# A change to a kernel

A Trainium2 kernel in raw Bass. Each change is traced through the code before it is run; then its result is given, and at the end why.

## The inputs

From the reference program:

~~~python
D_MODEL = 1024
BATCH = 1
SEQ = 256
DEPTH = 2
CTX_LEN = 256
GRID_W = 64
N_MIXERS = 2
N_MOD = 9
D_FF = 2816
S5_GROUP = 16
S5_GROUPS = D_MODEL // S5_GROUP
S5_STATE = 64
GDN_HEADS = 8
GDN_DK = D_MODEL // GDN_HEADS
GDN_DV = D_MODEL // GDN_HEADS
GDN_CONV = 5
GDN_CHUNK = 64
EPS = 1e-6
N_LAYERS_A = (DEPTH + 1) // 2
N_LAYERS_B = DEPTH // 2
kernel_name = "hybrid_s5_gdn_macaron_prefix_dit"
~~~

The reference program's inputs, by name, type and shape:

~~~text
x: float32 [1, 256, 1024]
c: float32 [1, 1024]
ctx: float32 [1, 256, 1024]
c_ctx: float32 [1024]
mod_w: float32 [2, 1024, 9216]
mod_b: float32 [2, 9216]
norm_g: float32 [2, 3, 1024]
ffn_w13: float32 [2, 2, 1024, 5632]
ffn_w2: float32 [2, 2, 2816, 1024]
s5_a_re: float32 [1, 2, 64, 64]
s5_a_im: float32 [1, 2, 64, 64]
s5_log_dt: float32 [1, 2, 64]
s5_b_re: float32 [1, 2, 64, 64, 16]
s5_b_im: float32 [1, 2, 64, 64, 16]
s5_c_re: float32 [1, 2, 64, 16, 64]
s5_c_im: float32 [1, 2, 64, 16, 64]
s5_d: float32 [1, 1024]
s5_glu_w: float32 [1, 1024, 2048]
s5_glu_b: float32 [1, 2048]
gdn_w_in: float32 [1, 1024, 4128]
gdn_conv_w: float32 [1, 5, 3072]
gdn_a_log: float32 [1, 2, 8]
gdn_dt_bias: float32 [1, 2, 8]
gdn_norm_g: float32 [1, 128]
gdn_w_out: float32 [1, 1024, 1024]
final_g: float32 [1024]
~~~

## The kernel

This version passes the check below. Parts that the changes do not touch are left out, as marked.

~~~python
from contextlib import ExitStack
import numpy as np
import concourse.bass as bass
from concourse import mybir
F32 = mybir.dt.float32
F32R = mybir.dt.float32r
ACT = mybir.ActivationFunctionType
ALU = mybir.AluOpType
P = 128
D = 1024
KT = D // P
CTX = 256
LAT = 256
T = CTX + LAT
# ... lines 15 to 20 left out
ROWS = LAT // GRID_W
BLK = 2048
# ... lines 23 to 25 left out
C16 = 16
L = 8
# ... lines 28 to 33 left out
H = 8
CH = 128
NCH = T // CH
SUB = CH // 2
# ... lines 38 to 40 left out
PHASES = [*ffn_phases(0), ("glu", KT, BLK), *ffn_phases(1), *ffn_phases(2), ("gdn", 2 * H, BLK), ("wo", KT // 2, BLK),
          *ffn_phases(3)]
BASE = {}
_at = 0
for _n, _b, _c in PHASES:
    BASE[_n] = _at
    _at += _b
BLOCKS = _at
COUNT = {n: b for n, b, _ in PHASES}
# ... lines 50 to 65 left out
NORMS = [(0, 0, 0, "ffn"), (0, 1, 0, "s5"), (0, 2, 0, "ffn"), (1, 0, 0, "ffn"), (1, 1, 0, "gdn"), (1, 2, CTX, "ffn")]
NORM_OF_FFN = [0, 2, 3, 5]
X_STAGE_OF_FFN = [0, 2, 3, 5]
X_UPDATES = [len(PARTS) * KT // 2 if k == "ffn" else KT // 2 for _, _, _, k in NORMS]
X_BEFORE = [sum(X_UPDATES[:m]) for m in range(len(NORMS) + 1)]
SUM_STEPS = 1 + 2 * (KT - 2)
PIECES = [(2 if c0 == 0 else 1) * KT for _, _, c0, _ in NORMS]
def pieces_before(m, of=("ffn", "s5", "gdn")):
# ... lines 74 to 79 left out
def program(nc, A, out):
    ctx = ExitStack()
    with ctx:
        def sem(name):
            return ctx.enter_context(nc.semaphore(name))
        def pair(name):
            return [sem(f"{name}{i}") for i in range(2)]
        def sb(name, shape, dt=F32, stack=None):
            return (stack or ctx).enter_context(nc.sbuf_tensor(name, shape, dt))
        x = sb("x", [P, KT, T])
        raw = sb("raw", [P, 2, BLK])
        whi = sb("whi", [P, 2, BLK], F32R)
        wlo = sb("wlo", [P, 2, BLK], F32R)
# ... lines 93 to 103 left out
        modb = sb("modb", [P, 2, NMOD * KT])
        early = ExitStack()
        m8 = sb("m8", [P, 64], F32, early)
# ... lines 107 to 114 stand in the diff
            return consts[:, CONSTS.index(name), :]
        ffn = ExitStack()
        hidh = sb("hidh", [P, PARTS[0][1], T], F32R, ffn)
# ... lines 118 to 124 left out
        hh = sb("hh", [P, KT, T], F32R, ffn)
        hl = sb("hl", [P, KT, T], F32R, ffn)
# ... lines 127 to 145 left out
        blk_done = pair("blk_done")
# ... lines 147 to 158 left out
        x_ready = pair("x_ready")
# ... lines 160 to 162 left out
        def mm3(pe, dst, slot, c, xh, xl, first, last):
            w_h, w_l = whi[:, slot, c:c + P], wlo[:, slot, c:c + P]
            pe.matmul(dst, w_h, xh, start=first, stop=False)
            pe.matmul(dst, w_h, xl, start=False, stop=False)
            return pe.matmul(dst, w_l, xh, start=False, stop=last)
        def mm3_pair(pe, dsts, slot, cs, xh, xl, first, last):
            for part_, moving in enumerate((xh, xl, xh)):
                of = wlo if part_ == 2 else whi
# ... lines 171 to 173 left out
        def load_halves(sp, name, s, use, blk):
            for half in range(2):
                c = slice(HALF * half, min(HALF * half + HALF, COLS[name]))
                sp.wait_ge(wlo_ready[half][s], 1 + use)
                sp.dma_start(raw[:, s, c], blk[:, c]).then_inc(raw_in[half][s], 16)
        def load_blocks(sp, name, first=0, end=None):
# ... lines 180 to 183 left out
        def weights_in(pe, half, s, use):
            pe.wait_ge(wlo_ready[half][s], 1 + use + 1)
        def split_hi(act, s, use):
            act.wait_ge(blk_done[s], 1 + use)
            for half in range(2):
                c = slice(HALF * half, HALF * half + HALF)
                act.wait_ge(raw_in[half][s], 16 * use + 16)
                act.activation(whi[:, s, c], raw[:, s, c], ACT.Copy).then_inc(whi_ready[half][s], 1)
        def split_lo(dve, s, use):
            for half in range(2):
                c = slice(HALF * half, HALF * half + HALF)
                dve.wait_ge(whi_ready[half][s], use + 1)
                dve.tensor_tensor(wlo[:, s, c], raw[:, s, c], whi[:, s, c].bitcast(F32), ALU.subtract)\
                    .then_inc(wlo_ready[half][s], 1)
        def blocks(eng, name, split, work, written_out=None):
            n, u0 = COUNT[name] // 2, BASE[name] // 2
            whole = n - (BASE[name] + COUNT[name] == BLOCKS)
            def one(i):
                split(eng, 1, u0 + i)
                work(i, 0)
                split(eng, 0, u0 + i + 1)
                work(i, 1)
            loop(eng, whole, written_out, one)
            if whole < n:
                split(eng, 1, u0 + n - 1)
                work(n - 1, 0)
                work(n - 1, 1)
# ... lines 211 to 230 left out
        def root_act(act, m):
            c0 = NORMS[m][2] if m < len(NORMS) else CTX
            if m:
                for q in range(2):
                    act.wait_ge(x_ready[q], 1 + X_BEFORE[m])
# ... lines 236 to 253 left out
        def norm_pe(pe, m):
# ... lines 255 to 259 left out
            pe.matmul(dst, const("mean"), tmp[:, KT - 1, c0:T], start=False, stop=True).then_inc(ss_ready, 1)
        def squares_pool(pool, m):
            c0 = NORMS[m][2] if m < len(NORMS) else CTX
            u0 = 1 + X_BEFORE[m] - KT // 2
            def updated(q, n):
                if m:
                    pool.wait_ge(x_ready[q], u0 + n)
# ... lines 267 to 273 left out
            with pool.Fori(0, KT // 2 - 1) as i:
                for q in range(2):
# ... lines 276 to 278 left out
                    pool.tensor_tensor(std[:, c0:T], std[:, c0:T], rstd[:, c0:T], ALU.add).then_inc(sum_step, 1)
                    pool.wait_ge(sum_step, SUM_STEPS * m + 4 * i + 2 * q + 3)
        def norm_dve(dve, m):
# ... lines 282 to 298 left out
            def low_part(k):
                for j, w in enumerate(hs):
# ... lines 301 to 303 left out
                    dve.scalar_tensor_tensor(
                        out=part(hl, k, w, turned), in0=part(tmp, k, w, False),
                        scalar=mods[:, layer, bass.ds(3 * n * KT + k, 1), w:w + 1].rearrange("p a b -> p (a b)"),
                        in1=part(hh, k, w, turned).bitcast(F32), op0=ALU.add, op1=ALU.subtract).then_inc(norm_done, 1)
# ... lines 308 to 316 left out
        def final_dve(dve):
            m = len(NORMS)
            dve.wait_ge(std_ready, m + 1)
            dve.reciprocal(rstd[:, CTX:T], std[:, CTX:T]).then_inc(rstd_ready, 1)
            dve.wait_ge(rstd_ready, m + 1)
            with dve.Fori(0, KT) as k:
                dve.scalar_tensor_tensor(
                    out=tmp[:, bass.ds(k, 1), CTX:T].rearrange("p a t -> p (a t)"),
                    in0=x[:, bass.ds(k, 1), CTX:T].rearrange("p a t -> p (a t)"), scalar=fg[:, bass.ds(k, 1)],
                    in1=rstd[:, CTX:T], op0=ALU.mult, op1=ALU.mult).then_inc(fin_ready, 1)
# ... lines 327 to 336 left out
        def ffn_pe(pe, f):
            c0, stage = NORMS[NORM_OF_FFN[f]][2], X_STAGE_OF_FFN[f]
            made = pieces_before(NORM_OF_FFN[f], ("ffn", "gdn"))
            for p, (t0, t1) in enumerate(PARTS):
# ... lines 341 to 343 left out
                def up(i):
                    for s in range(2):
# ... lines 346 to 356 left out
                        last.then_inc(blk_done[s], 1)
# ... lines 358 to 361 left out
                def down(i):
                    for s in range(2):
# ... lines 364 to 366 left out
                        for q in range(2):
                            pe.wait_ge(x_ready[q], 1 + X_BEFORE[stage] + KT // 2 * p + 2 * i + s)
# ... lines 369 to 379 left out
                            else:
                                last.then_inc(blk_done[s], 1)
# ... lines 382 to 389 left out
        def ffn_act(act, f):
            c0 = NORMS[NORM_OF_FFN[f]][2]
            for p, (t0, t1) in enumerate(PARTS):
# ... lines 393 to 398 left out
                def silu(i, s):
                    act.wait_ge(blk_done[s], 1 + BASE[a] // 2 + i + 1)
                    act.wait_ge(hid_ready[s], 1 + pairs + i)
                    act.activation(gt[:, s, c0:T], PS[:, s, c0:T], ACT.Silu).then_inc(sil_ready[s], 1)
                    if f == 0:
                        tables_act(act, BASE[a] + 2 * i + s)
# ... lines 405 to 413 left out
        def ffn_dve(dve, f):
            c0 = NORMS[NORM_OF_FFN[f]][2]
            layer, n_ = NORMS[NORM_OF_FFN[f]][0:2]
            for p, (t0, t1) in enumerate(PARTS):
# ... lines 418 to 427 left out
                def update(i, s):
                    if mods_where(f, p):
                        if hosts + 2 * i + s < KT:
                            mods_dve(dve, g, hosts + 2 * i + s)
                    elif g and (i, s) == ((0, 0) if hosts == KT else (1, 0)):
                        mods_take(dve, g)
                    if p == 0 and g and (i, s) == (0, 0):
                        dve.wait_ge(mods_ready, mods_done(layer, n_, 2))
                    dve.wait_ge(acc_even, KT // 2 * (len(PARTS) * f + p) + 2 * i + s + 1)
                    add_to_x(dve, layer, n_, 4 * i + 2 * s, c0, 4, None).then_inc(x_ready[0], 1)
                    dve.wait_ge(blk_done[s], 1 + BASE[b] // 2 + i + 1)
                    add_to_x(dve, layer, n_, 4 * i + 2 * s + 1, c0, 5, None).then_inc(x_ready[1], 1)
                    if f == 0:
                        tables_dve(dve, BASE[b] + 2 * i + s)
# ... lines 442 to 445 left out
        def add_to_x(dve, layer, n, dt, c0, bank, order):
            for w in halves(c0):
                xv, pv = x[:, bass.ds(dt, 1), cols(w)], PS[:, bank, cols(w)]
                if order == "sk":
                    xv = xv.rearrange("p a (k s) -> p (a s) k", s=L)
                    pv = None
                elif order == "turned":
                    xv = xv.rearrange("p a (r c) -> p (a r) c", r=ROWS)
                    pv = PS[:, bank, 0:LAT].rearrange("p (c r) -> p r c", r=ROWS)
# ... lines 455 to 525 left out
        def mods_derived(dve, g):
            vector = mods[:, :, :, :].rearrange("p l a w -> p (l a) w")[:, 16 * g:16 * g + 16, :]
            for h_ in range(2):
                layer, n, kind = vector_kind(2 * g + h_)
                one = vector[:, KT * h_:KT * h_ + KT, :]
# ... lines 531 to 787 left out
            step_dve(dve, dve.scalar_tensor_tensor(out=zs[:, L - 1, :], in0=const("m16")[:, 0:C16], scalar=sd[:, b:b + 1],
                                                   in1=zs[:, L - 1, :], op0=ALU.mult, op1=ALU.add))
# ... lines 790 to 800 left out
        def cx_pool(pool, b, r):
# ... lines 802 to 810 left out
            for d in range(2):
                pr, pi = (powers(b, i, d, 0, L + 1, d == 1) for i in range(2))
                first = channels(cf[:, :, (0, 2)[r], :], d, L + 1)
# ... lines 814 to 901 left out
        def load_y(sp, b):
            sp.dma_start(cxS[:, b % 2, :, :, :, :].rearrange("p r g n c -> p r (g n c)"), cxd[b].rearrange("r p g n c -> p r (g n c)")).then_inc(y5_in[b % 2], 16)
            for st in range(L):
                src = bass.AP(zd.tensor, zd.offset + b * P * ZW * C16 + (L - 1 - st) * C16,
                              [[ZW * C16, C16], [C16 * ZW * C16, 8], [1, P]])
                sp.dma_start(mS[C16 * st:C16 * st + C16, b % 2, :, :], src).then_inc(y5_in[b % 2], 16)
# ... lines 908 to 910 left out
        def s5_sp(sp):
            tables_stored(sp)
            for q in range(2):
                sp.wait_ge(x_ready[q], 1 + X_BEFORE[1])
            load_v(sp, 0)
            for part_, (k0, k1) in enumerate(S5_PARTS):
                sp.wait_ge(hh_ready, pieces_before(1) + 2 * k1)
                sp.dma_start(hd.rearrange("(k p) t -> p k t", p=P)[:, k0:k1, :],
                             hS[:, k0:k1, :, :].rearrange("p k s c -> p k (s c)")).then_inc(hd_out[part_], 16)
                load_e(sp, part_)
                sp.wait_ge(hd_out[part_], 16)
                for st in range(L):
                    src = bass.AP(hd.tensor, hd.offset + k0 * P * T + st * NK, [[T, C16], [C16 * T, 8 * (k1 - k0)], [1, NK]])
                    sp.dma_start(U[C16 * st:C16 * st + C16, 8 * k0:8 * k1, :], src).then_inc(u_in[part_], 16)
# ... lines 925 to 984 left out
        def s5_dve(dve):
# ... lines 986 to 1017 left out
            def glu(i, s):
                dt = 2 * i + s
                dve.wait_ge(sig_ready[s], i + 1)
                dve.scalar_tensor_tensor(out=gt[:, s, :], in0=PS[:, s, :], scalar=glub[:, 0, bass.ds(dt, 1)],
                                         in1=gt[:, s, :], op0=ALU.add, op1=ALU.mult).then_inc(glu_ready[s], 1)
# ... lines 1023 to 1029 left out
                last.then_inc(x_ready[s], 1)
# ... lines 1031 to 1054 left out
        def s5_act(act):
# ... lines 1056 to 1058 left out
            def high_part(k):
                act.wait_ge(gelu_ready, k + 1)
                act.activation(hh[:, k, :], hS[:, k, :, :].rearrange("p s c -> p (s c)"), ACT.Copy).then_inc(zh_ready, 1)
            def decays(b):
                if b >= 2:
                    act.wait_ge(g_ready, 2 * (b - 1))
                act.activation(mlS[:, b % 2, :, 1:NK], m8[:, 8 * b:8 * b + 8].unsqueeze(2).to_broadcast([P, 8, NK - 1]), ACT.Copy)\
                    .then_inc(ml_ready, 1)
# ... lines 1067 to 1069 left out
            for b in range(NB5):
# ... lines 1071 to 1076 left out
                act.activation(Yt[:, b % 2, :, :].rearrange("p (r g) k -> p r g k", g=2), y, ACT.Copy).then_inc(Yt_ready, 1)
                act.wait_ge(Yt_ready, b + 1)
                for st in range(L):
                    dst = bass.AP(yd.tensor, yd.offset + b * P * T + st * NK, [[T, C16], [C16 * T, 8], [1, NK]])
                    act.dma_start(dst, Yt[C16 * st:C16 * st + C16, b % 2, :, :]).then_inc(y_out[b % 2], 16)
# ... lines 1082 to 1091 left out
            def gate(i, s):
                act.wait_ge(blk_done[s], 1 + BASE["glu"] // 2 + i + 1)
                act.wait_ge(x_ready[s], 1 + X_BEFORE[1] + i)
                act.activation(gt[:, s, :], PS[:, 2 + s, :], ACT.Sigmoid, bias=glub[:, 1, bass.ds(2 * i + s, 1)]).then_inc(sig_ready[s], 1)
            blocks(act, "glu", split_hi, gate)
        def glu_pe(pe):
            with pe.Fori(0, KT // 2) as i:
                for s in range(2):
# ... lines 1100 to 1108 left out
                    last.then_inc(blk_done[s], 1)
        gst = ExitStack()
        pk = sb("pk", [P, 2, CTX + 4], F32, gst)
        pv = sb("pv", [P, 2, CTX + 4], F32, gst)
        pq = sb("pq", [P, 1, LAT + 4], F32, gst)
        ck = [sb(f"ck{i}", [P, 2, CTX], F32, gst) for i in range(2)]
        cq = [sb(f"cq{i}", [P, 1, LAT], F32, gst) for i in range(2)]
# ... lines 1116 to 1120 left out
        DTm = sb("DTm", [P, 2, NCH, CH], F32, gst)
        gcr = sb("gcr", [P, NCH * CH], F32R, gst)
        maskr = sb("maskr", [P, 2, CH], F32R, gst)
        eyer = sb("eyer", [P, CH], F32R, gst)
        selr = sb("selr", [P, 2 * H], F32R, gst)
        gcpad = sb("gcpad", [P, NCH, 32], F32, gst)
# ... lines 1127 to 1132 left out
        NT = sb("NT", [P, 2, NCH, CH], F32, gst)
# ... lines 1134 to 1141 left out
        S = sb("S", [P, 2, CH], F32, gst)
# ... lines 1143 to 1146 left out
        on = sb("on", [P, 2, CH], F32, gst)
        yt = sb("yt", [P, LAT], F32, gst)
        vec = sb("vec", [P, 7, NCH, 2, H], F32, gst)
# ... lines 1150 to 1152 left out
        gpar = sb("gpar", [P, 2, 2 * H], F32, gst)
        gng = sb("gng", [P, 1], F32, gst)
# ... lines 1155 to 1160 stand in the diff
               "ntT": 3, "nn": 3, "bt": 2, "bb": 2, "x0": 2, "xx": 2, "prod": 20, "eva": 12, "evd": 20, "RS": 6, "qS": 4, "r2": 6,
               "TV": 8, "vn": 8, "KV": 6, "AV": 4, "S": 6, "o1": 4, "oo": 4, "osum": 1, "oss": 2, "oroot": 2, "orec": 1, "on": 1,
               "oT": 1, "yt": 1, "yh": 1, "yl": 1}
        gs_ = {n: sem("g_" + n) for n in PER}
        gp_in = sem("gp_in")
        gstep = sem("gstep")
        gact = sem("gact")
# ... lines 1168 to 1173 stand in the diff
        def need(eng, name, h, n):
            eng.wait_ge(gs_[name], PER[name] * h + n)
        def told(ins, name):
            ins.then_inc(gs_[name], 1)
        ORDER = [(0, 1, 2, 3), (1, 0, 3, 2)]
        ACT_ROUNDS = [0, 1, 2, 4, 6, 8]
# ... lines 1180 to 1213 stand in the diff
            act.activation(gw[:, 2, :, :], gw[:, 1, :, :], ACT.Exp).then_inc(gact, 1)
            act.wait_ge(gstep, 3)
            act.activation(gw[:, 4, :, :], gw[:, 3, :, :], ACT.Ln).then_inc(gact, 1)
        def decays_act(act):
            act.wait_ge(gstep, GATE_G + 3)
            act.activation(vec[:, EG, :, :, :].rearrange("p c d h -> p c (d h)"),
# ... lines 1220 to 1245 stand in the diff
            step(dve.tensor_tensor(q, e, q, ALU.subtract))
            step(dve.reciprocal(w, u))
            step(dve.tensor_tensor(q, q, w, ALU.mult))
            dve.wait_ge(gact, 4)
            step(dve.tensor_tensor(q, q, ln, ALU.add))
            step(dve.scalar_tensor_tensor(out=q, in0=a, scalar=0.0, in1=q, op0=ALU.max, op1=ALU.add))
            g = vec[:, GG, :, :, :].rearrange("p c d h -> p c (d h)")
            step(dve.scalar_tensor_tensor(out=g, in0=q, scalar=-1.0, in1=ea, op0=ALU.mult, op1=ALU.mult))
            assert n[0] == GATE_G
# ... lines 1255 to 1273 stand in the diff
            return slice(SUB * i, SUB * i + SUB)
        def chunk(c):
            return slice(CH * c, CH * c + CH)
# ... lines 1277 to 1281 left out
        def project_pe(pe, h, s, n0, n1, meets_norm=False):
            c0 = (0, CTX)[s]
            for n in range(n0, n1):
                k, part_, i = n // 6, n % 6 // 2, n % 2
                if n == 0:
                    weights_in(pe, 0, s, BASE["gdn"] // 2 + h)
                if n == 3 * KT:
                    weights_in(pe, 1, s, BASE["gdn"] // 2 + h)
                if meets_norm and n % 6 == 0:
                    pe.wait_ge(norm_done, pieces_before(4, ("ffn", "gdn")) + 2 * (k + 1))
                last = pe.matmul(PS[:, 2 * s + i, 0:T - c0], (whi, whi, wlo)[part_][:, s, (2 * k + i) * P:(2 * k + i + 1) * P],
                                 (hh, hl, hh)[part_][:, k, c0:T], start=n < 2, stop=n >= 6 * KT - 2)
                if n == 6 * KT - 1:
# ... lines 1295 to 1314 stand in the diff
                need(pe, "square", h, 2)
                for c in range(NCH):
                    pe.matmul(PS[:, bank, c:c + 1], sqk[:, chunk(c)], const("one")[:, 0:1], start=True, stop=True)
# ... lines 1318 to 1320 left out
            def turn_output(h):
                need(pe, "on", h, 1)
                for c in range(2):
# ... lines 1324 to 1339 stand in the diff
                need(pe, "silu", h, 2)
                need(pe, "norms", h, 1)
# ... lines 1342 to 1352 left out
                for d in range(2):
                    need(pe, "nt", h, d + 1)
                    for c in range(NCH):
# ... lines 1356 to 1364 stand in the diff
                    for d in range(2):
                        last = small(pe, PS[sub(1 - d), 6, c * SUB:(c + 1) * SUB], NT[sub(d), d, c, sub(1 - d)], eye_sub[sub(d), :], d, 1 - d)
# ... lines 1367 to 1372 left out
            def invert(h):
                for rnd in range(10):
                    for d in range(2):
# ... lines 1376 to 1410 left out
                        elif rnd == 8:
                            for c in range(NCH):
                                small(pe, PS[sub(d), banks[0], c * SUB:(c + 1) * SUB], X[sub(d), d, c, :], eye_sub[sub(d), :], d, d)
                                last = small(pe, PS[sub(d), banks[1], c * SUB:(c + 1) * SUB], NNo[sub(1 - d), c, :],
                                             X[sub(1 - d), d, c, :], 1 - d, d)
                        else:
# ... lines 1417 to 1430 stand in the diff
                    if j:
                        for d in range(2):
# ... lines 1433 to 1450 left out
                    for d in range(2):
# ... lines 1452 to 1455 left out
                        if j >= 2:
                            need(pe, "o1", h, 2 * (j - 2) + d + 1)
                            told(pe.matmul(PS[:, 6 + d, chunk(1)], at[:, d, c - 2, :], vn[:, d, :], start=True, stop=True), "AV")
                        beside(BESIDE)
                    if j == 2 and h + 1 < H:
# ... lines 1461 to 1467 stand in the diff
                invert(h)
                if h + 1 < H:
                    if h:
                        need(pe, "yt", h - 1, 1)
                    decays(h + 1, (2, 3))
# ... lines 1473 to 1503 stand in the diff
                c = slice(HALF * half, HALF * half + HALF)
                if half == 0:
                    act.wait_ge(blk_done[s], 1 + use)
                act.wait_ge(raw_in[half][s], 16 * use + 16)
                act.activation(whi[:, s, c], raw[:, s, c], ACT.Copy).then_inc(whi_ready[half][s], 1)
            def take_kv(h):
                act.wait_ge(blk_done[0], 1 + u0 + h + 1)
                for bank, t in ((0, pk), (1, pv)):
                    told(act.activation(t[:, :, 2:CTX + 2], PS[:, bank, :].rearrange("p (a t) -> p a t", a=2), ACT.Copy), "pc")
            def take_qz(h):
                act.wait_ge(blk_done[1], 1 + u0 + h + 1)
                told(act.activation(pq[:, :, 2:LAT + 2], PS[:, 2:3, 0:LAT], ACT.Copy), "pc")
                if h >= 3:
                    need(act, "yt", h - 3, 1)
                told(act.activation(zb[h % 3][:, :], PS[:, 3, 0:LAT], ACT.Copy), "zr")
            def silu(h, j):
                t = (ck[h % 2], cv, cq[h % 2], zb[h % 3])[j]
                if j < 3:
                    need(act, "conv", h, 5 * j + 5)
                    told(act.activation(t[:, :, :], t[:, :, :], ACT.Silu), "silu")
                else:
                    need(act, "zr", h, 1)
                    told(act.activation(t[:, :], t[:, :], ACT.Silu), "silu")
# ... lines 1527 to 1531 left out
            def exponents(h, banks):
                if h:
                    need(act, "at", h - 1, 2)
                for d in range(2):
                    need(act, "gcB", h, d + 1)
                    for c in range(NCH):
                        last = act.activation(DTm[:, d, c, :], PS[:, banks[d], chunk(c)], ACT.Exp, bias=vec[:, NGC, c, d, h:h + 1])
                    told(last, "dexp")
# ... lines 1540 to 1547 left out
            def prepare(h):
# ... lines 1549 to 1558 left out
                for c in range(NCH):
                    told(act.activation(vt[:, c, :], PS[:, 6, chunk(c)], ACT.Copy, scale=stdk[:, c:c + 1]), "vt")
                for d in range(2):
                    need(act, "ntT", h, d + 1)
# ... lines 1563 to 1569 stand in the diff
            def invert(h):
                for n, rnd in enumerate(ACT_ROUNDS):
                    for d in range(2):
# ... lines 1573 to 1576 left out
                        copies = {0: [(BT, 0)], 1: [(BT, 1), (BB, 2)], 2: [(BB, 1)]}.get(rnd, [(BT, 0)])
                        rows_ = sub(d) if rnd == 8 else slice(0, P)
# ... lines 1579 to 1585 stand in the diff
                for d in range(2):
                    need(act, "evd", h, 15 + d)
# ... lines 1588 to 1590 left out
            def chain(h):
# ... lines 1592 to 1596 left out
                for j in range(2, NCH):
                    for d in range(2):
                        need(act, "qS", h, 2 * (j - 2) + d + 1)
# ... lines 1600 to 1620 stand in the diff
                chain(h)
                if h + 1 < H:
# ... lines 1623 to 1629 stand in the diff
                for n, (src, dst, which) in enumerate(((pk, ck[h % 2], 1), (pv, cv, 2), (pq, cq[h % 2], 0))):
                    for tap in range(5):
                        yield n, tap, src, dst, convw[:, bass.ds(h, 1), which, tap:tap + 1].rearrange("p a b -> p (a b)")
            def conv(h, n, tap, src, dst, w):
                win = src[:, :, tap:tap + CTX]
                if tap == 0:
                    need(dve, "pc", h, n + 1)
                    told(dve.tensor_scalar(dst[:, :, :], win, w, None, ALU.mult), "conv")
                else:
                    need(dve, "conv", h, 5 * n + tap)
                    told(dve.scalar_tensor_tensor(out=dst[:, :, :], in0=win, scalar=w, in1=dst[:, :, :], op0=ALU.mult, op1=ALU.add), "conv")
# ... lines 1641 to 1701 left out
            def invert(h):
                ahead = list(conv_steps(h + 1)) if h + 1 < H else []
                for rnd in range(10):
                    for d in range(2):
# ... lines 1706 to 1722 left out
                        else:
                            last = dve.tensor_copy(XX[sub(d), d, :, sub(1 - d)],
                                                   PS[sub(d), banks[2], 0:NCH * SUB].rearrange("p (c t) -> p c t", c=NCH))
                        told(last, "evd")
# ... lines 1727 to 1733 stand in the diff
                            c = ORDER[d][j]
                            need(dve, "RS", h, 2 * (j - 1) + d + 1)
                            told(dve.scalar_tensor_tensor(out=r2[:, d, :], in0=PS[:, 4 + d, chunk(0)], scalar=vec[:, EG, c, d, h:h + 1],
# ... lines 1737 to 1747 left out
                                told(dve.tensor_copy(S[:, d, :], PS[:, 4 + d, chunk(2)]), "S")
# ... lines 1749 to 1757 left out
                    if j >= 2:
                        for d in range(2):
                            need(dve, "AV", h, 2 * (j - 2) + d + 1)
                            need(dve, "o1", h, 2 * (j - 2) + d + 1)
# ... lines 1762 to 1780 stand in the diff
                invert(h)
                chain(h)
# ... lines 1783 to 1785 left out
            output_gated(H - 1, 4)
            def update(i, s):
# ... lines 1788 to 1794 stand in the diff
                told(pool.tensor_copy(yh[:, bass.ds(h + 1, 1), :], yt[:, :].unsqueeze(1)), "yh")
                need(pool, "yh", h, 1)
                told(pool.tensor_tensor(yl[:, bass.ds(h + 1, 1), :], yt[:, :].unsqueeze(1), yh[:, bass.ds(h + 1, 1), :].bitcast(F32), ALU.subtract), "yl")
# ... lines 1798 to 1805 left out
        def prime(eng, *sems):
            for group in sems:
                for one in group:
                    eng.sem_inc(one, 1)
        @block.sync
        def _(sp):
# ... lines 1812 to 1814 left out
            def load_both(name, g, k0, end):
                for j in range(COUNT[name]):
                    if name == "f1p0a" and j == 2:
                        for q in range(2):
                            sp.wait_ge(x_ready[q], 1 + X_BEFORE[2])
# ... lines 1820 to 1836 left out
            for name, _, _ in PHASES:
# ... lines 1838 to 1841 left out
                elif name == "gdn":
                    load_blocks(sp, name, 0, 1)
                    for s in range(2):
                        sp.wait_ge(x_ready[s], 1 + X_BEFORE[4])
                    for dst, src in ((gwa[:, :, :], A["g_w"]), (convw[:, :, :, :], A["g_conv"]), (gpar[:, :, :], A["g_par"]), (gng[:, :], A["g_ng"])):
                        sp.dma_start(dst, src).then_inc(gp_in, 16)
# ... lines 1848 to 1853 left out
            if "final" in STAGES:
                sp.wait_ge(fin_ready, KT)
                sp.dma_start(out, tmp[:, :, CTX:T]).then_inc(out_done, 16)
            else:
                for q in range(2):
                    sp.wait_ge(x_ready[q], 1 + X_BEFORE[len(NORMS)])
# ... lines 1860 to 1946 left out
def constants():
# ... lines 1948 to 1951 left out
    joins = []
    for level in range(2):
        j = C16 << level
        b, k = np.arange(SUB // 2) // j, np.arange(SUB // 2) % j
        for d in range(2):
            col = 2 * j * b + j * (1 - d) + k
# ... lines 1958 to 1964 stand in the diff
    return np.moveaxis(v.reshape(*v.shape[:-1], KT, P), -1, 0)
def weight_blocks(w, cut):
# ... lines 1967 to 1982 left out
def layout_gdn(I):
    w = I["gdn_w_in"][0]
    conv = I["gdn_conv_w"][0].reshape(5, 3, H, P).transpose(3, 2, 1, 0)
# ... lines 1986 to 1990 left out
def layout(inputs):
    I = {n: np.asarray(v) for n, v in inputs.items()}
    a = {"x": np.ascontiguousarray(tiles(np.concatenate([I["ctx"][0], I["x"][0]], axis=0)).transpose(0, 2, 1)),
         "consts": constants(),
         "cvec": np.tile(np.stack([tiles(I["c_ctx"]), tiles(I["c"][0])], axis=-1), (1, 1, 16)),
# ... lines 1996 to 2025 left out
~~~

## The check

Each version is built for the chip and then run in the instruction-level simulator with its race detector on. The run must end, and the outputs must be finite and agree with the reference within bounds. A version can fail by a data race, a semaphore race, a deadlock, NaN or inf, wrong values, a read of memory that it has not written, or a refusal by the build. The simulator fills memory that was never written with NaN and refuses most reads of bytes that still belong to an earlier tile.

## Change 1, to the kernel above

~~~diff
--- before.py
+++ after.py
@@ -107,8 +107,7 @@
         sd = sb("sd", [P, KT], F32, early)
         early.close()
         gwa = sb("gwa", [P, KT, 4 * H])
-        gwah = sb("gwah", [P, KT, 4 * H], F32R)
-        gwal = sb("gwal", [P, KT, 4 * H], F32R)
+        gwx = sb("gwx", [P, KT, 8 * H], F32R)
         cvec = sb("cvec", [P, KT, 32])
         PS = ctx.enter_context(nc.psum_tensor("PS", [P, 8, 512], F32))
         def const(name):
@@ -1155,6 +1154,7 @@
         yh = sb("yh", [P, H + 1, LAT], F32R, gst)
         yl = sb("yl", [P, H + 1, LAT], F32R, gst)
         gst.close()
+        grow = NT[:, 0, :, :]
         BETA, NBETA, GG, GC, EG, EK, NGC = range(7)
         PER = {"pc": 3, "zr": 1, "conv": 15, "silu": 4, "square": 2, "ss": 1, "norms": 5, "kroot": 1,
                "kT": 1, "vT": 1, "vt": 4, "kd": 2, "gram": 2, "gcB": 2, "dexp": 2, "nt": 2, "at": 2,
@@ -1168,6 +1168,8 @@
         gate_mm = sem("gate_mm")
         gate_done = sem("gate_done")
         gba_ready = sem("gba_ready")
+        gate_rows = sem("gate_rows")
+        zeros = sem("zeros")
         rows_turned = sem("rows_turned")
         rows_high = sem("rows_high")
         rows_low = sem("rows_low")
@@ -1180,34 +1182,37 @@
         BESIDE = 2
         def gates_pe(pe):
             pe.wait_ge(gba_ready, 2)
+            for k in range(KT):
+                pe.matmul(PS[0:64, 7, :], gwx[:, k, :], hh[:, k, :], start=k == 0, stop=False)
+                last = pe.matmul(PS[0:64, 7, :], gwx[:, k, :], hl[:, k, :], start=False, stop=k == KT - 1)
+            last.then_inc(gate_mm, 1)
+        def gates_turned_pe(pe):
+            pe.wait_ge(gate_rows, 1)
             for c in range(NCH):
-                dst = PS[:, 7, 32 * c:32 * c + 32]
-                for k in range(KT):
-                    th, tl = hh[:, k, c * CH:(c + 1) * CH], hl[:, k, c * CH:(c + 1) * CH]
-                    pe.matmul(dst, th, gwah[:, k, :], start=k == 0, stop=False)
-                    pe.matmul(dst, tl, gwah[:, k, :], start=False, stop=False)
-                    last = pe.matmul(dst, th, gwal[:, k, :], start=False, stop=k == KT - 1)
+                last = pe.matmul(PS[:, 6, 32 * c:32 * c + 32], grow[0:64, c, :], const("m16")[0:64, SUB:SUB + 32], start=True, stop=True)
             last.then_inc(gate_mm, 1)
         def decays_pe(pe):
             pe.wait_ge(gstep, GATE_G)
             for c in range(NCH):
                 for d in range(2):
                     at_ = 128 + 16 * c + 8 * d
-                    pe.matmul(PS[:, 7, at_:at_ + 8], const(f"tri{d}"), vec[:, GG, c, d, :], start=True, stop=True)
-                last = pe.matmul(PS[:, 7, 192 + 16 * c:208 + 16 * c], const("one"), vec[:, GG, c, :, :].rearrange("p a b -> p (a b)"),
+                    pe.matmul(PS[:, 6, at_:at_ + 8], const(f"tri{d}"), vec[:, GG, c, d, :], start=True, stop=True)
+                last = pe.matmul(PS[:, 6, 192 + 16 * c:208 + 16 * c], const("one"), vec[:, GG, c, :, :].rearrange("p a b -> p (a b)"),
                                  start=True, stop=True)
             last.then_inc(gate_mm, 1)
+        def decays_turned_pe(pe):
             pe.wait_ge(gate_done, 1)
             for c in range(NCH):
                 for r in range(2):
-                    last = pe.matmul(PS[32 * r:32 * r + 32, 6, c * CH:(c + 1) * CH], gcpad[:, c, :], const("eye"), start=True, stop=True,
+                    last = pe.matmul(PS[32 * r:32 * r + 32, 5, c * CH:(c + 1) * CH], gcpad[:, c, :], const("eye"), start=True, stop=True,
                                      tile_position=(0, 32 * r))
             last.then_inc(rows_turned, 1)
+        def gates_split_act(act):
+            act.wait_ge(gp_in, 16 * 4)
+            act.activation(gwx[:, :, 0:4 * H], gwa[:, :, :], ACT.Copy).then_inc(gba_ready, 1)
         def gates_act(act):
-            raw_ba = PS[:, 7, 0:128].rearrange("p (c j) -> p c j", j=32)
-            act.wait_ge(gp_in, 16 * 4)
-            act.activation(gwah[:, :, :], gwa[:, :, :], ACT.Copy).then_inc(gba_ready, 1)
-            act.wait_ge(gate_mm, 1)
+            raw_ba = PS[:, 6, 0:128].rearrange("p (c j) -> p c j", j=32)
+            act.wait_ge(gate_mm, 2)
             act.activation(vec[:, BETA, :, :, :].rearrange("p c d h -> p c (d h)"), raw_ba[:, :, 0:16], ACT.Sigmoid).then_inc(gact, 1)
             act.activation(gpar[:, 0, :], gpar[:, 0, :], ACT.Exp).then_inc(gact, 1)
             act.wait_ge(gstep, 2)
@@ -1220,26 +1225,23 @@
                            vec[:, GC, :, :, :].rearrange("p c d h -> p c (d h)"), ACT.Exp).then_inc(gact, 1)
             act.activation(vec[:, EK, :, :, :].rearrange("p c d h -> p c (d h)"), gw[:, 8, :, :], ACT.Exp).then_inc(gact, 1)
             act.activation(gw[:, 9, :, :], gw[:, 7, :, :], ACT.Exp).then_inc(gact, 1)
-            act.activation(eyer[:, :], const("eye"), ACT.Copy).then_inc(rows_high, 1)
-            act.activation(selr[:, :], const("m16")[:, 0:2 * H], ACT.Copy).then_inc(rows_high, 1)
             act.wait_ge(rows_turned, 1)
             for r in range(2):
-                act.activation(gcr[32 * r:32 * r + 32, :], PS[32 * r:32 * r + 32, 6, :], ACT.Copy).then_inc(rows_high, 1)
-        def gates_dve(dve):
+                act.activation(gcr[32 * r:32 * r + 32, :], PS[32 * r:32 * r + 32, 5, :], ACT.Copy).then_inc(rows_high, 1)
+        def gates_dve(dve, beside):
             n = [0]
             def step(ins):
                 n[0] += 1
                 ins.then_inc(gstep, 1)
                 dve.wait_ge(gstep, n[0])
-            raw_ba = PS[:, 7, 0:128].rearrange("p (c j) -> p c j", j=32)
+            raw_ba = PS[:, 6, 0:128].rearrange("p (c j) -> p c j", j=32)
             dtb = gpar[:, 1, :].unsqueeze(1).to_broadcast([P, NCH, 2 * H])
             ea = gpar[:, 0, :].unsqueeze(1).to_broadcast([P, NCH, 2 * H])
-            dve.wait_ge(gba_ready, 1)
-            dve.tensor_tensor(gwal[:, :, :], gwa[:, :, :], gwah[:, :, :].bitcast(F32), ALU.subtract).then_inc(gba_ready, 1)
-            dve.wait_ge(gact, 1)
+            dve.wait_ge(gate_mm, 2)
             a, na, e, u, ln, q, w, tot, rest = (gw[:, i, :, :] for i in range(9))
             step(dve.tensor_tensor(a, raw_ba[:, :, 16:32], dtb, ALU.add))
             step(dve.scalar_tensor_tensor(out=na, in0=a, scalar=-1.0, in1=a, op0=ALU.mult, op1=ALU.min))
+            beside()
             dve.wait_ge(gact, 3)
             step(dve.tensor_scalar(u, e, 1.0, None, ALU.add))
             step(dve.tensor_scalar(q, u, -1.0, None, ALU.add))
@@ -1255,19 +1257,18 @@
         def decays_dve(dve):
             tot, rest = gw[:, 7, :, :], gw[:, 8, :, :]
             gc = vec[:, GC, :, :, :].rearrange("p c d h -> p c (d h)")
-            dve.wait_ge(gate_mm, 2)
-            dve.tensor_copy(gc, PS[:, 7, 128:192].rearrange("p (c j) -> p c j", j=16)).then_inc(gstep, 1)
-            dve.tensor_copy(tot, PS[:, 7, 192:256].rearrange("p (c j) -> p c j", j=16)).then_inc(gstep, 1)
-            dve.tensor_scalar(vec[:, NBETA, :, :, :].rearrange("p c d h -> p c (d h)"),
-                              vec[:, BETA, :, :, :].rearrange("p c d h -> p c (d h)"), -1.0, None, ALU.mult)
+            dve.wait_ge(gate_mm, 3)
+            dve.tensor_copy(gc, PS[:, 6, 128:192].rearrange("p (c j) -> p c j", j=16)).then_inc(gstep, 1)
+            dve.tensor_copy(tot, PS[:, 6, 192:256].rearrange("p (c j) -> p c j", j=16)).then_inc(gstep, 1)
             dve.wait_ge(gstep, GATE_G + 2)
             dve.tensor_tensor(rest, tot, gc, ALU.subtract).then_inc(gstep, 1)
             dve.tensor_copy(gcpad[:, :, 0:2 * H], gc)
             dve.tensor_scalar(vec[:, NGC, :, :, :].rearrange("p c d h -> p c (d h)"), gc, -1.0, None, ALU.mult).then_inc(gate_done, 1)
-            for d in range(2):
-                dve.tensor_scalar(maskr[:, d, :], const(f"tri{d}"), 1e30, -1e30, ALU.mult, ALU.add).then_inc(rows_low, 1)
+            dve.tensor_scalar(vec[:, NBETA, :, :, :].rearrange("p c d h -> p c (d h)"),
+                              vec[:, BETA, :, :, :].rearrange("p c d h -> p c (d h)"), -1.0, None, ALU.mult)
+        def rows_dve(dve):
             dve.wait_ge(rows_high, 4)
-            dve.tensor_tensor(gcr[32:64, :], PS[32:64, 6, :], gcr[32:64, :].bitcast(F32), ALU.subtract).then_inc(rows_low, 1)
+            dve.tensor_tensor(gcr[32:64, :], PS[32:64, 5, :], gcr[32:64, :].bitcast(F32), ALU.subtract).then_inc(rows_low, 1)
         def half_columns(t, d, level):
             return t.rearrange("p (b two j) -> p b two j", two=2, j=16 << level)[:, :, 1 - d, :]
         def sub(i):
@@ -1295,20 +1296,22 @@
                     last.then_inc(blk_done[s], 1)
         def gdn_pe(pe):
             project_pe(pe, 0, 0, 0, 6 * KT, meets_norm=True)
-            project_pe(pe, 0, 1, 0, 6 * KT)
             gates_pe(pe)
+            project_pe(pe, 0, 1, 0, 3 * KT)
+            gates_turned_pe(pe)
+            project_pe(pe, 0, 1, 3 * KT, 6 * KT)
             need(pe, "pc", 0, 2)
-            project_pe(pe, 1, 0, 0, 6 * KT)
-            need(pe, "pc", 0, 3)
-            need(pe, "zr", 0, 1)
-            project_pe(pe, 1, 1, 0, 6 * KT)
+            project_pe(pe, 1, 0, 0, 2 * KT)
             decays_pe(pe)
+            project_pe(pe, 1, 0, 2 * KT, 4 * KT)
+            decays_turned_pe(pe)
+            project_pe(pe, 1, 0, 4 * KT, 6 * KT)
             pe.wait_ge(rows_high, 4)
-            pe.wait_ge(rows_low, 3)
+            pe.wait_ge(rows_low, 4)
             def decays(h, banks):
                 for d in range(2):
                     dst = PS[:, banks[d], :]
-                    pe.matmul(dst, selr[0:64, H * d + h:H * d + h + 1].to_broadcast([64, CH]), gcr[0:64, :], start=True, stop=False)
+                    pe.matmul(dst, selr[:, H * d + h:H * d + h + 1].to_broadcast([P, CH]), gcr[:, :], start=True, stop=False)
                     told(pe.matmul(dst.rearrange("p (c t) -> p c t", c=NCH), eyer[:, :], maskr[:, d, :].unsqueeze(1).to_broadcast([P, NCH, CH]),
                                    start=False, stop=True), "gcB")
             def squares_summed(h, bank):
@@ -1324,16 +1327,15 @@
                     last = pe.transpose(PS[:, 2, chunk(c)], on[:, c, :], const("eye"))
                 told(last, "oT")
             def prepare(h):
-                k, q, ahead, beside = ck[h % 2], cq[h % 2], h + 1 < H, 0 < h < H - 1
+                k, q, ahead = ck[h % 2], cq[h % 2], h + 1 < H
                 kf, vf, qf = (t[:, :, :].rearrange("p a t -> p (a t)") for t in (k, cv, q))
                 need(pe, "silu", h, 1)
-                if h == 0:
-                    need(pe, "dexp", h, 2)
                 for c in range(NCH):
                     last = pe.matmul(PS[:, 5, chunk(c)], kf[:, chunk(c)], kf[:, chunk(c)], start=True, stop=True)
                 told(last, "gram")
                 if h:
                     need(pe, "oo", h - 1, 4)
+                need(pe, "dexp", h, 2)
                 for c in range(NCH):
                     last = pe.transpose(PS[:, 7, chunk(c)], kf[:, chunk(c)], const("eye"))
                 told(last, "kT")
@@ -1356,9 +1358,10 @@
                         for i in range(2):
                             last = small(pe, PS[sub(i), (1, 4)[d], c * SUB:(c + 1) * SUB], NT[sub(i), d, c, sub(i)], eye_sub[sub(i), :], i, i)
                     told(last, "ntT")
-                    if beside:
-                        if d == 0:
-                            need(pe, "dexp", h, 2)
+                    if ahead:
+                        if h == 0 and d == 0:
+                            need(pe, "pc", 0, 3)
+                            need(pe, "zr", 0, 1)
                         project_pe(pe, h + 1, 1, (0, 2 * KT)[d], (2 * KT, 6 * KT)[d])
                 need(pe, "vt", h, 4)
                 for c in range(NCH):
@@ -1417,14 +1420,34 @@
                             for c in range(NCH):
                                 last = small(pe, PS[sub(d), banks[2], c * SUB:(c + 1) * SUB], BT[sub(d), d, c, :], BB[sub(d), d, c, :], d, d)
                         told(last, "prod")
+            def mix(s, ab, k):
+                w, of = slice((2 * k + ab) * P, (2 * k + ab + 1) * P), PS[:, 2 * ab + s, 0:LAT]
+                pe.matmul(of, whi[:, s, w], yh[:, 1 + k, :], start=k == 0, stop=False)
+                pe.matmul(of, whi[:, s, w], yl[:, 1 + k, :], start=False, stop=False)
+                return pe.matmul(of, wlo[:, s, w], yh[:, 1 + k, :], start=False, stop=k == KT - 1)
+            def mix_first(s, n0, n1):
+                for n in range(n0, n1):
+                    k, part_, ab = n // 6, n % 6 // 2, n % 2
+                    if n == 0:
+                        weights_in(pe, 0, s, BASE["wo"] // 2)
+                        for q in range(2):
+                            pe.wait_ge(x_ready[q], X_BEFORE[4] + s)
+                    if n == 3 * KT:
+                        weights_in(pe, 1, s, BASE["wo"] // 2)
+                    if n % 6 == 0:
+                        need(pe, "yl", k, 1)
+                    pe.matmul(PS[:, 2 * ab + s, 0:LAT], (whi, whi, wlo)[part_][:, s, (2 * k + ab) * P:(2 * k + ab + 1) * P],
+                              (yh, yl, yh)[part_][:, 1 + k, :], start=n < 2, stop=False)
             def chain(h):
                 kf, qf = (t[:, :, :].rearrange("p a t -> p (a t)") for t in (ck[h % 2], cq[h % 2]))
                 at_ = [0]
                 def beside(n):
+                    end = min(at_[0] + n, 6 * KT)
                     if h + 2 < H:
-                        end = min(at_[0] + n, 6 * KT)
                         project_pe(pe, h + 2, 0, at_[0], end)
-                        at_[0] = end
+                    elif h == H - 1:
+                        mix_first(0, at_[0], min(end, 6 * (KT - 1)))
+                    at_[0] = end
                 need(pe, "at", h, 2)
                 beside(2 * BESIDE)
                 for j in range(NCH):
@@ -1461,7 +1484,7 @@
                         need(pe, "dexp", h + 1, 1)
                         squares_summed(h + 1, 2)
                 beside(6 * KT)
-            decays(0, (4, 5))
+            decays(0, (4, 7))
             squares_summed(0, 6)
             prepare(0)
             for h in range(H):
@@ -1473,31 +1496,24 @@
                 chain(h)
                 if h + 1 < H:
                     prepare(h + 1)
-            def mix(i, s, ab, k0, k1):
-                for k in range(k0, k1):
-                    last = mm3(pe, PS[:, 2 * ab + s, 0:LAT], s, (2 * k + ab) * P, yh[:, 1 + k, :], yl[:, 1 + k, :], k == 0, k == KT - 1)
-                return last
-            need(pe, "yl", H - 2, 1)
-            for i in range(COUNT["wo"] // 2):
-                for s in range(2):
-                    weights_in(pe, 0, s, BASE["wo"] // 2 + i)
-                    weights_in(pe, 1, s, BASE["wo"] // 2 + i)
-                    for ab in range(2):
-                        pe.wait_ge(x_ready[ab], 1 + X_BEFORE[4] + 2 * i + s - 1)
-                    if (i, s) == (0, 0):
-                        for ab in range(2):
-                            mix(i, s, ab, 0, KT - 1)
-                        need(pe, "on", H - 1, 1)
-                        for c in range(2):
-                            last = pe.transpose(PS[:, 4, chunk(c)], on[:, c, :], const("eye"))
-                        told(last, "oT")
-                        need(pe, "yl", H - 1, 1)
-                        for ab in range(2):
-                            last = mix(i, s, ab, KT - 1, KT)
-                    else:
-                        for ab in range(2):
-                            last = mix(i, s, ab, 0, KT)
-                    last.then_inc(blk_done[s], 1)
+            mix_first(1, 0, 6 * (KT - 1))
+            need(pe, "on", H - 1, 1)
+            for c in range(2):
+                last = pe.transpose(PS[:, 4, chunk(c)], on[:, c, :], const("eye"))
+            told(last, "oT")
+            need(pe, "yl", H - 1, 1)
+            for s in range(2):
+                for ab in range(2):
+                    last = mix(s, ab, KT - 1)
+                last.then_inc(blk_done[s], 1)
+            for s in range(2):
+                for half in range(2):
+                    weights_in(pe, half, s, BASE["wo"] // 2 + 1)
+                for ab in range(2):
+                    pe.wait_ge(x_ready[ab], 1 + X_BEFORE[4] + 2 + s - 1)
+                    for k in range(KT):
+                        last = mix(s, ab, k)
+                last.then_inc(blk_done[s], 1)
         def gdn_act(act):
             u0 = BASE["gdn"] // 2
             def split_half(s, use, half):
@@ -1563,7 +1579,7 @@
                     told(act.activation(NN[:, d, :, :].rearrange("p c t -> p (c t)"), PS[:, (1, 4)[d], 0:NCH * SUB], ACT.Copy), "nn")
                     if h + 1 < H:
                         split_half(0, u0 + h + 2, d)
-                if 0 < h < H - 1:
+                if h + 1 < H:
                     take_qz(h + 1)
                 need(act, "ntT", h, 3)
                 told(act.activation(NNo[:, :, :].rearrange("p c t -> p (c t)"), PS[:, 6, 0:NCH * SUB], ACT.Copy), "nn")
@@ -1579,7 +1595,7 @@
                         for t, b in copies:
                             last = act.activation(t[rows_, d, :, :].rearrange("p c t -> p (c t)"), PS[rows_, banks[b], 0:NCH * SUB], ACT.Copy)
                         told(last, "eva")
-                    if rnd == 2 and h + 2 < H:
+                    if rnd == 2 and h + 1 < H:
                         split_half(1, u0 + h + 2, 0)
                     if rnd in (4, 6) and h + 1 < H:
                         silu(h + 1, (rnd - 4) // 2)
@@ -1600,21 +1616,27 @@
                         if j == 3:
                             need(act, "oo", h, d + 1)
                         told(act.activation(o1[:, d, :], PS[:, 6 + d, chunk(0)], ACT.Copy, scale=vec[:, EG, ORDER[d][j], d, h:h + 1]), "o1")
-                    if j == 2 and h + 2 < H:
+                    if j == 2 and h + 1 < H:
                         split_half(1, u0 + h + 2, 1)
+            gates_split_act(act)
             split_hi(act, 1, u0)
             split_hi(act, 0, u0 + 1)
             take_kv(0)
+            act.activation(eyer[:, :], const("eye"), ACT.Copy).then_inc(rows_high, 1)
+            act.activation(selr[:, :], const("m16")[:, 0:2 * H], ACT.Copy).then_inc(rows_high, 1)
+            act.wait_ge(gate_mm, 1)
+            act.activation(grow[0:64, :, :].rearrange("p c t -> p (c t)"), PS[0:64, 7, :], ACT.Copy).then_inc(gate_rows, 1)
+            gates_act(act)
             take_qz(0)
-            gates_act(act)
+            silu(0, 0)
+            silu(0, 1)
             split_hi(act, 1, u0 + 1)
-            for j in range(4):
-                silu(0, j)
+            decays_act(act)
+            take_kv(1)
+            exponents(0, (4, 7))
+            silu(0, 2)
+            silu(0, 3)
             squares(0)
-            take_kv(1)
-            take_qz(1)
-            decays_act(act)
-            exponents(0, (4, 5))
             prepare(0)
             for h in range(H):
                 invert(h)
@@ -1623,7 +1645,10 @@
                     prepare(h + 1)
             output_squares(H - 1)
             output_root(H - 1)
-            blocks(act, "wo", split_hi, lambda i, s: None)
+            u1 = BASE["wo"] // 2
+            split_hi(act, 0, u1 + 1)
+            split_hi(act, 1, u1 + 1)
+            split_hi(act, 0, u1 + 2)
         def gdn_dve(dve):
             u0 = BASE["gdn"] // 2
             def conv_steps(h):
@@ -1727,7 +1752,7 @@
                         if ahead:
                             conv(h + 1, *ahead.pop(0))
             def chain(h):
-                splits = h + 2 < H
+                splits = h + 1 < H
                 for j in range(NCH):
                     if j:
                         for d in range(2):
@@ -1762,19 +1787,32 @@
                             told(dve.tensor_tensor(oo[:, d, ORDER[d][j] - 2, :], o1[:, d, :], PS[:, 6 + d, chunk(1)], ALU.add), "oo")
                 need(dve, "oo", h, 4)
                 told(dve.tensor_tensor(oo[:, 0, :, :], oo[:, 0, :, :], oo[:, 1, :, :], ALU.add), "osum")
+            dve.wait_ge(gba_ready, 1)
+            dve.tensor_tensor(gwx[:, :, 4 * H:8 * H], gwa[:, :, :], gwx[:, :, 0:4 * H].bitcast(F32), ALU.subtract).then_inc(gba_ready, 1)
             split_lo(dve, 1, u0)
-            split_lo(dve, 0, u0 + 1)
             for t in (pk, pv, pq):
                 dve.memset(t[:, :, 0:2], 0.0)
                 dve.memset(t[:, :, CTX + 2:CTX + 4], 0.0)
+            split_lo(dve, 0, u0 + 1)
+            first = list(conv_steps(0))
+            for one in first[:5]:
+                conv(0, *one)
             dve.memset(gcpad[:, :, :], 0.0)
             for d in range(2):
                 dve.memset(XX[sub(1 - d), d, :, sub(d)], 0.0)
-            gates_dve(dve)
-            split_lo(dve, 1, u0 + 1)
-            for one in conv_steps(0):
+                dve.tensor_scalar(maskr[:, d, :], const(f"tri{d}"), 1e30, -1e30, ALU.mult, ALU.add).then_inc(rows_low, 1)
+            dve.memset(DTm[64:128, 0, :, :], 0.0).then_inc(zeros, 1)
+            dve.wait_ge(zeros, 1)
+            dve.tensor_copy(gcr[64:128, :], DTm[64:128, 0, :, :].rearrange("p c t -> p (c t)")).then_inc(rows_low, 1)
+            def conv_values():
+                for one in first[5:10]:
+                    conv(0, *one)
+            gates_dve(dve, conv_values)
+            for one in first[10:]:
                 conv(0, *one)
             decays_dve(dve)
+            split_lo(dve, 1, u0 + 1)
+            rows_dve(dve)
             norms(0, 6)
             prepare(0)
             for h in range(H):
@@ -1788,7 +1826,14 @@
                 for ab in range(2):
                     dve.wait_ge(blk_done[s], 1 + BASE["wo"] // 2 + i + 1)
                     add_to_x(dve, 1, 1, 2 * (2 * i + s) + ab, CTX, 2 * ab + s, "turned").then_inc(x_ready[ab], 1)
-            blocks(dve, "wo", split_lo, update)
+            u1 = BASE["wo"] // 2
+            split_lo(dve, 0, u1 + 1)
+            update(0, 0)
+            split_lo(dve, 1, u1 + 1)
+            update(0, 1)
+            split_lo(dve, 0, u1 + 2)
+            update(1, 0)
+            update(1, 1)
         def gdn_pool(pool):
             def split_output(h):
                 need(pool, "yt", h, 1)
@@ -1958,7 +2003,7 @@
             joins.append((q // (2 * j) == col // (2 * j)) & (q // j % 2 == d))
     made = {"mean": np.full((P, P), 1.0 / D), "one": np.ones((P, P)), "eye": r == c,
             "tri0": r <= c, "tri1": r >= c, "strict0": r < c, "strict1": r > c, "blocks": inner,
-            "joins": np.concatenate(joins, axis=1), "m16": r % C16 == c}
+            "joins": np.concatenate(joins, axis=1), "m16": (r % C16 == c) | (r % 32 == c - SUB)}
     return np.stack([np.asarray(made[n], np.float32) for n in CONSTS], axis=1)
 def tiles(v):
     v = np.asarray(v)
~~~

### Trace

1. The diff in order.
- gwah and gwal become one gwx [P, 8, 64]; grow aliases NT[:, 0].
- New semaphores gate_rows and zeros.
- PE: gate products go to PS[0:64, 7], are turned into bank 6, decays stay in bank 6, rows go to bank 5.
- ACT: split, gates and decays are reordered.
- DVE: gwx, memsets and convs are reordered, and `dve.wait_ge(gact, 1)` is dropped.
- decays read all 128 rows of gcr and selr, with banks (4, 7) for head 0.
- prepare projects (h+1, 1) for head 0 too.
- mix_first starts "wo" inside chain(7), in banks 0 and 2.
- wo splits are spread out, and m16 gains columns 64 to 95.

2. Arithmetic of the gate. Columns 0:32 of gwx hold the high part, 32:64 the low part. Row r of PS[0:64, 7] is then a high or a low product. m16[0:64, 64:96] is 1 where r % 32 == c - 64, so column j adds rows j and j+32. Shapes: grow [64, 128] by [64, 32] gives [128, 32] at 32c in bank 6, four chunks to column 128. The old m16 readers shown use columns 0:16, where c - 64 is negative, so they are unchanged.

3. Are rows 64:128 of gcr written before the wider read? DTm[64:128, 0] is zeroed, `dve.wait_ge(zeros, 1)` follows, and a copy into gcr increments rows_low. rows_low counts 2 masks + 1 copy + 1 low row = 4, and PE waits for 4. selr is written over all 128 partitions. rows_high counts eyer, selr and two rows = 4. Closed.

4. Deadlock at the start? ACT runs split_hi(1, u0), split_hi(0, u0+1), take_kv(0), then gate_mm 1. PE issues project(0, 0), then gates_pe after gba_ready 2, which DVE gives before its first split_lo. PE waits gate_rows after half of project(0, 1); ACT supplies it after take_kv(0), which needs only the finished project(0, 0). DVE's conv_values needs pc 2, already told. gstep GATE_G needs gact 4, and ACT gets there on gstep 2 and 3. gate_mm reaches 3 by decays_pe. split_lo(1, u0+1) is fed before decays_act. No cycle appears.

5. take_kv(1) overwrites pk and pv earlier. It follows silu(0, 0) and silu(0, 1), which wait for conv 5 and 10, the last reads of pk and pv. take_qz(1) follows silu(0, 2), at conv 15. Closed.

6. Weight slots. split_half(1, u0+h+2) now runs for h = 6, giving u0+8 = BASE["wo"] // 2. It waits blk_done[1] of project(7, 1), issued in prepare(6), before invert(6). The tail splits uses u1+1 (slots 0 and 1) and u1+2 (slot 0), the same set as `blocks`, less u1 of slot 1. The counts agree.

7. Bank 6 after gates_turned_pe. ACT: `act.wait_ge(gate_mm, 2)`, then Sigmoid of `raw_ba[:, :, 0:16]`. DVE: `dve.wait_ge(gate_mm, 2)`, then `tensor_tensor(a, raw_ba[:, :, 16:32], dtb, ALU.add)`. Both raw_ba are PS[:, 6, 0:128] on 128 partitions. Before, DVE waited `gact` 1, which the Sigmoid's completion gives, so its read came second. Does anything else order the two? ACT's next wait on DVE, gstep 2, comes after the Sigmoid. DVE's next wait on ACT, gact 3, comes after the add. Both are released by the same third increment of PE's sequence, namely gate_mm reaching 2. DVE may still be busy with the fifth conv or the memsets, but that is timing, not order. The Trainium skill's PSUM page states that a ScalarE read and a VectorE read of one bank and quadrant at once raise PSUM_COLLISION, disjoint columns included. This remains open.

8. The moved pad memsets. `dve.memset(t[:, :, 0:2], 0.0)` carries no increment. Next come split_lo(0, u0+1) and conv(0, ...) tap 0, which reads `src[:, :, 0:CTX]`, columns 0 and 1 of pk included. Its only wait is pc 1, from ACT's take_kv(0), which rests on blk_done[0] from PE. Does that chain pass through a DVE completion after the memsets? project(0, 0) uses slot 0 at u0, split in the previous phase; gba_ready came before the memsets. It does not. split_lo increments wlo_ready, on which DVE does not wait. Before, gates_dve's `dve.wait_ge(gstep, n[0])` stood between memset and conv. The Trainium skill's VectorE page says the pipeline drain does not make a same-engine read after write safe, though one intervening op removed it in measurement. Instructions do intervene here, so the silicon value is likely right; but no semaphore orders the pair, and the code itself waits on `zeros` for such a pair.

9. NBETA moves behind gate_done. BETA was written before gact 3, which DVE has waited for. Its readers are in omitted lines; nothing printed shows an early read.

10. mix_first in chain(7). The first `beside(2 * BESIDE)` writes n = 0..3 into banks 0 and 2, waiting weights, x_ready and yl for head 0 only. turn_output uses bank 2, and yt(6) consumes it. For h < 7 the loop has `need(pe, "yt", h - 1, 1)` before bank 2 is reused, but that stands under `if h + 1 < H`. The removed `need(pe, "yl", H - 2, 1)` covered head 6; now it is met only at k = 6, n = 36. Could PE overwrite bank 2 while DVE reads head 6's output? An ordering through evd waits depends on where turn_output and output_gated are called, which is left out. Possible, not proven.

11. Later mix waits. For i = 1, s = 0 the wait is X_BEFORE[4] + 2, one wo update past the primed count, so banks 0 and 2 have been read. For s = 1 it is two updates. Values and accumulation hold: start at k = 0, stop at k = 7.

12. Weighing. Arithmetic, counts and slot rotation come out right, so wrong values or a hang are unlikely. Three pairs lost the wait that ordered them: the ACT and DVE reads of bank 6, the pk pads before tap 0, and perhaps bank 2 in chain(7). The pk pads are met first and the bank 6 reads next, on printed lines. The forecast is a race report; the doubt is whether the detector counts read against read, and same-queue pairs with work between them.

Verdict before the run: it fails with a data race (chance of passing: 32 in 100).

### Result

The version failed with a data race.

~~~text
RaceCondition: Single-core race (core 0)
READ(pk) without proper synchronization with prior op WRITE(pk) which is DVE instruction #1342, but this READ is only synchronized with DVE instructions through #1338.
Prior Instruction I-15870 : DVE Memset out=[dt.float32@pk_set:[[520, 128], [260, 2], [1, 2]]] mode=Const constant=0 
Current Instruction I-15881 : DVE TensorScalarPtr wait:S[g_pc]>=1 out=[dt.float32@ck0_set:[[512, 128], [1, 512]]] in=[dt.float32@pk_set:[[520, 128], [260, 2], [1, 256]], dt.float32@convw_set+5:[[120, 128], [1, 1]]] op0=AluOpType.mult reverse0=False op1=AluOpType.bypass reverse1=False apply_transpose=False is_tensor_scalar_addr=False is_scalar_tensor_tensor=False is_tensor_tensor_scan=False negate_second_output=False  update:S[g_conv]++1
~~~

## Trying a fix

Step 8 found it: pad Memset #1342 on `pk` precedes tap 0's TensorScalarPtr, whose `g_pc` wait covers DVE only through #1338. The repair counts the pads on `zeros`. Step 7's dropped `gact` wait and step 10's missing `yt` wait, likely needed for bank 2, return too.

~~~diff
--- before.py
+++ after.py
@@ -1239,4 +1239,5 @@
             ea = gpar[:, 0, :].unsqueeze(1).to_broadcast([P, NCH, 2 * H])
             dve.wait_ge(gate_mm, 2)
+            dve.wait_ge(gact, 1)
             a, na, e, u, ln, q, w, tot, rest = (gw[:, i, :, :] for i in range(9))
             step(dve.tensor_tensor(a, raw_ba[:, :, 16:32], dtb, ALU.add))
@@ -1431,4 +1432,5 @@
                     if n == 0:
                         weights_in(pe, 0, s, BASE["wo"] // 2)
+                        need(pe, "yt", H - 2, 1)
                         for q in range(2):
                             pe.wait_ge(x_ready[q], X_BEFORE[4] + s)
@@ -1793,7 +1795,8 @@
             for t in (pk, pv, pq):
                 dve.memset(t[:, :, 0:2], 0.0)
-                dve.memset(t[:, :, CTX + 2:CTX + 4], 0.0)
+                dve.memset(t[:, :, CTX + 2:CTX + 4], 0.0).then_inc(zeros, 1)
             split_lo(dve, 0, u0 + 1)
             first = list(conv_steps(0))
+            dve.wait_ge(zeros, 3)
             for one in first[:5]:
                 conv(0, *one)
@@ -1803,5 +1806,5 @@
                 dve.tensor_scalar(maskr[:, d, :], const(f"tri{d}"), 1e30, -1e30, ALU.mult, ALU.add).then_inc(rows_low, 1)
             dve.memset(DTm[64:128, 0, :, :], 0.0).then_inc(zeros, 1)
-            dve.wait_ge(zeros, 1)
+            dve.wait_ge(zeros, 4)
             dve.tensor_copy(gcr[64:128, :], DTm[64:128, 0, :, :].rearrange("p c t -> p (c t)")).then_inc(rows_low, 1)
             def conv_values():
~~~

Three pad increments precede the wait for 3, and the `DTm` memset makes the fourth, so all six pads complete before tap 0 and the counts agree. The Sigmoid needs nothing from DVE's add, so `gact` 1 cannot close a cycle. The `yt` wait would hang only if head 6's output came from inside chain(7), which the same wait in earlier heads makes unlikely. A second hidden race in left-out lines is the main doubt. Chance of passing: 73 in 100.

The patched version passed the check.

The run confirms that the report is gone; the patched version was not run on a chip. Counting each pair's second memset suffices, because the first comes before it on DVE. The pad waits cure the race. The `gact` wait brings back the ACT-before-DVE order on bank 6 and leaves the `gate_mm` wait above it redundant. The `yt` wait does not return, as the try says: the line that the change removed is `need(pe, "yl", H - 2, 1)`, and the wait on `yt` is new. It is a guess at left-out lines and may add more order than needed by holding `mix_first` back. The `yt` wait was not tested alone.

## Why change 1 failed

Queue order on DVE is not counted as completion: a read needs an explicit drain, or a wait whose chain reaches an increment on a DVE compute instruction at or after the write. That queue order is not counted comes from the message. In the kernel before the change `gates_dve` ran between memsets and tap 0, and its `dve.wait_ge(gstep, n[0])` waits on later DVE increments.

On a chip (not run), harm is unlikely. The Trainium skill's VectorE page says the pipeline drain does not make a same-engine read after write safe, but that one intervening DVE op removed the staleness measured. Here five memsets and two `split_lo` subtractions intervene.

The trace in hindsight. The forecast before the first run was right, and step 8 decided it.

False words:
- Step 1: "decays stay in bank 6"; the diff moves them from `PS[:, 7, ...]` to bank 6.
- Step 7: "third increment"; gate_mm reaching 2 is the second.
- Step 7: "DVE's next wait on ACT, gact 3"; `beside()` runs first, and its conv waits for pc 2.

The runs do not settle the bank 6 doubt of step 7: the message names only pk, and the patched version restores `dve.wait_ge(gact, 1)`. Nor do they settle step 10, since the patched version adds the `yt` wait. Steps 9 and 10 rest on left-out lines.

To carry over. When a raw Bass change moves an instruction earlier on its own queue, list the self-waits it no longer passes, and check that each earlier write of the same engine that it reads, pad memsets included, is covered by an explicit drain, or by a wait in its chain on an increment of one of that engine's compute instructions at or after that write.
